# A change to a kernel

A Trainium2 kernel in Tile for eight cores. Each change is traced through the code before it is run; then its result is given, and at the end why.

## The inputs

From the reference program:

~~~python
D_MODEL = 1024
BATCH = 1
SEQ = 512
DEPTH = 1
N_META = 16
HGRN_HEADS = 8
HGRN_EXPAND = 128
HGRN_FDIM = HGRN_HEADS * HGRN_EXPAND
HGRN_VDIM = D_MODEL
HGRN_HEAD_V = HGRN_VDIM // HGRN_HEADS
CONV_DIM = D_MODEL
CONV_WIDTH = 3
D_FF = 2816
FFN_CONV_WIDTH = 3
CHUNK = 64
EPS = 1e-6
IN_SIZES = (HGRN_FDIM,
            HGRN_FDIM,
            HGRN_VDIM,
            HGRN_VDIM,
            CONV_DIM,
            CONV_DIM,
            CONV_DIM,
            D_MODEL,
            D_MODEL)
IN_TOTAL = sum(IN_SIZES)
kernel_name = "hgrn2_shortconv_gated_hybrid"
_drawn_inputs = setup_float32
def setup_float32(seed: int = 0) -> dict:
    key = jax.random.key(0)
    ks = jax.random.split(key, 16)
    f32 = jnp.float32
    nrm = lambda k, shape, s: jax.random.normal(k, shape, f32) * s
    return {
        "x": nrm(ks[0], (BATCH, SEQ, D_MODEL), 1.0),
        "meta_tokens": nrm(ks[1], (N_META, D_MODEL), 1.0),
        "lb_param": nrm(ks[2], (DEPTH + 1, HGRN_FDIM), 0.1),
        "attn_norm_w": 1.0 + nrm(ks[3], (DEPTH, D_MODEL), 0.02),
        "w_in": nrm(ks[4], (DEPTH, D_MODEL, IN_TOTAL), D_MODEL ** -0.5),
        "hgrn_norm_w": 1.0 + nrm(ks[5], (DEPTH, HGRN_HEAD_V), 0.02),
        "conv_w": nrm(ks[6], (DEPTH, CONV_WIDTH, CONV_DIM), CONV_WIDTH ** -0.5),
        "w_out": nrm(ks[7], (DEPTH, D_MODEL, D_MODEL), D_MODEL ** -0.5),
        "ffn_norm_w": 1.0 + nrm(ks[8], (DEPTH, D_MODEL), 0.02),
        "w_up": nrm(ks[9], (DEPTH, D_MODEL, 2 * D_FF), D_MODEL ** -0.5),
        "ffn_conv_w": nrm(ks[10], (DEPTH, FFN_CONV_WIDTH, D_FF), FFN_CONV_WIDTH ** -0.5),
        "ffn_conv_b": nrm(ks[11], (DEPTH, D_FF), 0.02),
        "w_down": nrm(ks[12], (DEPTH, D_FF, D_MODEL), D_FF ** -0.5),
        "final_norm_w": 1.0 + nrm(ks[13], (D_MODEL,), 0.02),
    }
def setup_float32(seed=0):
    import zlib
    import numpy as np
    out = dict(_drawn_inputs(seed))
    spreads = {}
    factors = {'lb_param': 8.0,
     'attn_norm_w': 2.991,
     'hgrn_norm_w': 31.369,
     'ffn_norm_w': 15.833,
     'ffn_conv_b': 21.591,
     'final_norm_w': 7.51}
    for name, (base, spread) in spreads.items():
        noise = np.random.default_rng([zlib.crc32(name.encode()), seed]).standard_normal(out[name].shape)
        drawn = base * np.exp(spread * noise) if base else spread * noise
        out[name] = __import__('jax').numpy.asarray(drawn.astype(out[name].dtype))
    for name, factor in factors.items():
        out[name] = (out[name] * factor).astype(out[name].dtype)
    return out
def setup_inputs():
    return {k: jnp.asarray(v).astype(jnp.bfloat16) for k, v in setup_float32(0).items()}
~~~

## The kernel

This version passes the check below. Parts that the changes do not touch are left out, as marked.

~~~python
import numpy as np
import ml_dtypes
from concourse import mybir
import concourse.bass as bass
BF = mybir.dt.bfloat16
F32 = mybir.dt.float32
A = mybir.AluOpType
AF = mybir.ActivationFunctionType
GROUPS = [list(range(8))]
EPS = 1e-6
AX = ("core_a", "core_b", "hbm")
T = 528
MT = 16
LEVELS = [1, 2, 4, 8, 16, 32, 64]
MASKED = [1, 2, 4, 8, 16, 32]
FFS = [128, 128, 96]
FOFF = [0, 128, 256]
def input_shard_spec():
    return {
        "lb_param": (None, AX),
        "conv_w": (None, None, AX),
        "ffn_conv_w": (None, None, AX),
        "ffn_conv_b": (None, AX),
        "w_down": (None, AX, None),
    }
# ... lines 26 to 29 left out
        left = (s % (2 * b)) < b
# ... lines 31 to 42 left out
    def __init__(self, root, chain):
        self._root, self._chain = root, chain
    def __getitem__(self, key):
        return Lazy(self._root, self._chain + [("__getitem__", (key,), {})])
    def rearrange(self, *a, **k):
        return Lazy(self._root, self._chain + [("rearrange", a, k)])
    def unsqueeze(self, *a):
        return Lazy(self._root, self._chain + [("unsqueeze", a, {})])
    def resolve(self):
        v = self._root.get()
        for name, a, k in self._chain:
            v = getattr(v, name)(*a, **k)
        return v
class PTile:
    def __init__(self, pool, tag, shape, dt):
        self.pool, self.tag, self.shape, self.dt = pool, tag, shape, dt
        self.tile, self.uses = None, 0
    def get(self):
        if self.tile is None:
            self.tile = self.pool.tile(self.shape, self.dt, name=self.tag)
        return self.tile
    def __getitem__(self, key):
        return Lazy(self, [("__getitem__", (key,), {})])
LAT = {"PE": 0.2, "ACT": 0.15, "DVE": 0.13, "POOL": 0.16, "SP": 2.2}
def _res(v):
    return v.resolve() if isinstance(v, Lazy) else v
class Sched:
    def __init__(self, nc, slots):
        self.nc, self.slots = nc, slots
        self.ops, self.acc = [], {}
        self.h = {"PE": nc.tensor, "ACT": nc.scalar, "DVE": nc.vector, "POOL": nc.gpsimd, "SP": nc.sync}
        self.avail = {}
        self.bias = 0.0
    @staticmethod
    def region(ap):
# ... lines 78 to 84 left out
        lo = hi = off % row
# ... lines 86 to 92 left out
        return ap.tensor.name, p0, p0 + int(pat[0][1]), lo, hi + 1
    def add(self, cands, reads, writes, lat=None):
        i = len(self.ops)
        deps = {}
        roots = set()
        for aps, isw in ((reads, False), (writes, True)):
            for ap in aps:
                if isinstance(ap, Lazy):
                    roots.add(ap._root)
                key, p0, p1, f0, f1 = self.region(ap)
                lst = self.acc.setdefault(key, [])
                for j, w, a0, a1, b0, b1 in lst:
                    if j != i and (w or isw) and a0 < p1 and p0 < a1 and b0 < f1 and f0 < b1:
                        kind = 2 if (w and not isw) else (1 if w else 0)
                        deps[j] = max(deps.get(j, 0), kind)
                lst.append((i, isw, p0, p1, f0, f1))
        for r in roots:
            r.uses += 1
        t0 = max([self.avail.get(self.region(a)[0], 0.0) for a in list(reads) + list(writes) if not isinstance(a, (Lazy, str))] + [0.0])
        self.ops.append(dict(c=cands, deps=deps, roots=roots, t0=t0, lat=lat, bias=self.bias))
        return i
    def run(self):
        ops = self.ops
# ... lines 116 to 120 left out
        def lat(j, eng, kind, eng2):
            if ops[j]["lat"] is not None and kind == 2:
                return ops[j]["lat"]
            if kind == 0:
                return 0.1
            if kind == 1 and eng == eng2:
                return 0.0
            return LAT[eng]
# ... lines 129 to 133 left out
        ready = [i for i in range(n) if ndep[i] == 0]
# ... lines 135 to 137 left out
        left, held = {}, {}
        order = []
        while ready:
            best = []
            for i in ready:
                o = ops[i]
                need = [r for r in o["roots"] if r not in left]
                ts = 0.0
                ok = True
                for r in need:
                    fl = slot_free[r.tag]
                    if not fl:
                        ok = False
                    else:
                        ts = max(ts, min(fl))
                if not ok:
                    continue
                b = None
                for c in o["c"]:
                    t = max(free[c[0]], o["t0"], ts)
                    for j, kind in o["deps"].items():
                        t = max(t, end[j] + lat(j, eng[j], kind, c[0]))
                    if b is None or t + c[1] < b[0] + b[1][1] - 1e-6:
                        b = (t, c)
                best.append((b[0], -prio[i] - o["bias"], i, b[1]))
            assert best, "no PSUM slot"
            tmin = min(best)[0]
            e0 = min(best)[3][0]
            cand = [x for x in best if x[3][0] == e0 and x[0] <= tmin + 0.06]
            t, _, i, c = min(cand, key=lambda x: (x[1], x[0]))
            ready.remove(i)
            o = ops[i]
            eng[i], end[i] = c[0], t + c[1]
            free[c[0]] = t + c[1]
            for r in o["roots"]:
                if r not in left:
                    fl = slot_free[r.tag]
                    fl.remove(min(fl))
                    left[r] = r.uses
                    held[r] = 0.0
                left[r] -= 1
                held[r] = max(held[r], end[i])
                if left[r] == 0:
                    slot_free[r.tag].append(held[r] + 0.15)
            order.append((t, len(order), i, c))
            for s, _ in succ[i]:
                ndep[s] -= 1
# ... lines 185 to 192 left out
def _isap(v):
    return isinstance(v, Lazy) or hasattr(v, "partition_size")
def _n(ap):
    f = 1
    for s, m in ap.ap[1:]:
        f *= int(m)
    return f
def _dur(eng, name, kw, n):
    aps = [v for v in kw.values() if _isap(v)]
    psum = any(isinstance(v, Lazy) for v in aps)
# ... lines 203 to 219 left out
class Eng:
    def __init__(self, sch, engs):
        self.sch, self.engs = sch, engs
    def __getattr__(self, name):
        def rec(*, r=(), w=(), n=None, dur=None, **kw):
            writes = [v for k, v in kw.items() if k in ("out", "accum_out") and _isap(v)] + list(w)
            reads = [v for k, v in kw.items() if k not in ("out", "accum_out") and _isap(v)] + list(r)
            if n is None:
                o = kw["out"]
                n = _n(o) if not isinstance(o, Lazy) else None
            def mk(e):
                def fn(h):
                    a = {k: _res(v) for k, v in kw.items()}
                    if e == "ACT" and name == "tensor_copy":
                        h.copy(a["out"], a["in_"])
                    elif name == "memset":
                        h.memset(a["out"], a["constant"])
                    else:
                        getattr(h, name)(**a)
                return fn
            self.sch.add([(e, dur if dur is not None else _dur(e, name, kw, n), mk(e)) for e in self.engs], reads, writes)
        return rec
class Pe:
    def __init__(self, sch):
        self.sch = sch
    def matmul(self, out, lhsT, rhs, cf=1.0, **kw):
        n = _n(rhs)
        f = cf * (4.0 if rhs.dtype == F32 else 1.0)
        self.sch.add([("PE", max(0.03, n * 0.00052 * f), lambda h: h.matmul(_res(out), lhsT=lhsT, rhs=rhs, **kw))], [lhsT, rhs], [out])
    def transpose(self, out, in_, ident):
        self.sch.add([("PE", 0.07, lambda h: h.transpose(_res(out), in_, ident))], [in_, ident], [out])
def kernel(tc, ins, outs):
    nc = tc.nc
    x_d, out_d = ins["x"][0], outs[0][0]
    table = _const_table()
    NCOL = table.shape[1]
    ctab = nc.inline_tensor(table, name="ctab")
    itab = nc.inline_tensor(np.eye(128, dtype=np.float32).astype(ml_dtypes.bfloat16), name="itab")
    pid_s = nc.sync.partition_id()
    with tc.sbuf_pool(name="sb", bufs=1) as pool, \
            tc.psum_pool(name="pS", bufs=6) as pS, tc.psum_pool(name="pO", bufs=2) as pO:
        sch = Sched(nc, {"ps": 6, "po": 2})
        V, S, G, P = Eng(sch, ["DVE"]), Eng(sch, ["ACT"]), Eng(sch, ["POOL"]), Pe(sch)
        AV, AG, DG = Eng(sch, ["ACT", "DVE"]), Eng(sch, ["ACT", "POOL"]), Eng(sch, ["POOL", "DVE"])
        def st(shape, dt, name):
            return pool.tile(shape, dt, name=name)
        def ps(shape, dt=F32):
            return PTile(pS, "ps", shape, dt)
        bus = [1.0]
        qt = {"SP": 0.0, "ACT": 0.0, "POOL": 0.0}
        def load(out, in_, eng="SP", bw=330e3):
            h = {"SP": nc.sync, "ACT": nc.scalar, "POOL": nc.gpsimd}[eng]
            with tc.manual_schedule():
                h.dma_start(out=out, in_=in_)
            sz = 2 * int(out.ap[0][1]) * _n(out)
            start = max(bus[0], qt[eng] + 1.1)
            qt[eng] += 0.5
            bus[0] = start + max(sz / bw, 0.01)
            sch.avail[out.tensor.name] = max(sch.avail.get(out.tensor.name, 0.0), bus[0] + 1.2)
        ident_t = st([128, 128], BF, "ident_t")
        xt = [st([128, 1024], BF, f"xt{a}") for a in range(4)]
# ... lines 281 to 284 left out
        frow = st([4, 384], BF, "frow")
        win = [st([128, 8, 128], BF, f"win{g}") for g in range(9)]
        wua = st([128, 8, 352], BF, "wua")
        wuv = st([128, 8, 352], BF, "wuv")
# ... lines 289 to 294 left out
        ones = st([128, 128], BF, "ones")
# ... lines 296 to 301 left out
        def load_w(g):
            load(win[g][:], w_d[:, :, bass.ds(pid_s * 128 + g * 1024, 128)], bw=180e3)
# ... lines 304 to 332 left out
        for m, sz in enumerate(FFS):
# ... lines 334 to 347 left out
        pw = pO.tile([128, 512], F32, name="po")
        NWARM = 9
# ... lines 350 to 358 left out
        para = st([128, 8], F32, "para")
        par = st([128, 14], F32, "par")
        parf = st([128, 12], F32, "parf")
        def params():
            pp = ps([128, 8], BF)
            P.transpose(pp[:], prowa[:], ident[0:8, 0:8])
            V.tensor_copy(out=para[:], in_=pp[:])
        lb = st([128, 1], F32, "lb")
        oml = st([128, 1], F32, "oml")
        dl = st([128, 1], F32, "dl")
        SIG = []
        def sigmoid(out, in_, **kw):
            S.activation(out=out, in_=in_, func=AF.Sigmoid, w=["sig%d" % len(SIG)], **kw)
            SIG.append("sig%d" % len(SIG))
        def params2():
            pp = ps([128, 14], BF)
            P.transpose(pp[:], prow[:], ident[0:14, 0:14])
            V.tensor_copy(out=par[:], in_=pp[:])
            V.tensor_tensor(out=dl[:], in0=par[:, 0:1], in1=par[:, 1:2], op=A.subtract)
            sigmoid(lb[:], dl[:])
            sigmoid(oml[:], dl[:], scale=-1.0)
        combA = st([128, 128], F32, "combA")
        combB = st([128, 128], F32, "combB")
        def params3():
            G.tensor_copy(out=combA[:], in_=cst[:, 512:640])
            G.tensor_copy(out=combB[:], in_=cst[:, 640:768])
            for m in range(3):
                pf_ = ps([128, 4], BF)
                P.transpose(pf_[:], frow[:, m * 128:(m + 1) * 128], ident[0:4, 0:4])
                V.tensor_copy(out=parf[:, m * 4:m * 4 + 4], in_=pf_[:])
        ss = [st([128, 1], F32, f"ss{i}") for i in range(5)]
        rs = [st([128, 1], F32, f"rs{i}") for i in range(5)]
        sqj = {e: st([128, 1024], BF, f"sqj{e}") for e in ("ACT", "DVE")}
        uT = {"A": st([128, 8, 272], BF, "uTA"), "B": st([128, 8, 256], BF, "uTB")}
        def square_sum(src, n, w, acc, wide, engs=("ACT", "DVE")):
            def act(h):
                h.activation(out=sqj["ACT"][0:n, 0:w], in_=_res(src), func=AF.Square, accum_out=acc)
            def dve(h):
                h.scalar_tensor_tensor(out=sqj["DVE"][0:n, 0:w], in0=src, scalar=1.0, in1=src, op0=A.mult, op1=A.mult, accum_out=acc)
            c = {"ACT": ("ACT", 0.19 + w * 0.000833, act), "DVE": ("DVE", 0.16 + w / 960, dve)}
            sch.add([c[e] for e in engs], [src], [acc])
        def stage0(src, n, g, t0, ci):
            a, b = ss[ci][0:n, :], rs[ci][0:n, :]
            square_sum(src, n, 1024, a, False)
            V.tensor_scalar(out=a, in0=a, scalar1=1.0 / 1024, scalar2=EPS, op0=A.mult, op1=A.add)
            G.tensor_tensor(out=b, in0=a, in1=mhalf[0:n, 0:1], op=A.pow)
            V.tensor_scalar(out=src, in0=src, scalar1=b, scalar2=None, op0=A.mult)
            pt = ps([128, 8, n], BF)
            for k in range(8):
                P.transpose(pt[:, k, :], src[:, k * 128:(k + 1) * 128], ident[0:n, 0:n])
            hk = 4 if n > 16 else 8
            for k0 in range(0, 8, hk):
                V.tensor_tensor(out=uT[g][:, k0:k0 + hk, t0:t0 + n], in0=pt[:, k0:k0 + hk, :], in1=para[:, k0:k0 + hk].unsqueeze(2).to_broadcast([128, hk, n]), op=A.mult)
        OFF = {"A": 16, "B": 0}
        W = {"A": 272, "B": 256}
        def proj(g, w, lo):
            n = W[g] - lo
            p = ps([128, n])
            for k in range(8):
                P.matmul(p[:], win[w][:, k, :], uT[g][:, k, lo:W[g]], start=(k == 0), stop=(k == 7))
            return p
        St = {}
        def fqv(g):
            n = W[g]
            o = OFF[g]
            sg = st([128, n], F32, f"sg{g}")
            f = st([128, n], F32, f"f{g}")
            kr = st([128, n], F32, f"kr{g}")
            k1 = st([128, n], BF, f"k1{g}")
            p = proj(g, 1, 0)
            sigmoid(sg[:], p[:])
            V.tensor_scalar(out=f[:], in0=sg[:], scalar1=oml[:], scalar2=lb[:], op0=A.mult, op1=A.add)
            V.tensor_scalar(out=kr[:], in0=f[:], scalar1=-1.0, scalar2=1.0, op0=A.mult, op1=A.add)
            G.tensor_copy(out=k1[:], in_=kr[:])
            lo = 14 if g == "A" else 0
            qsg = st([128, n - lo], F32, f"qsg{g}")
            qs = st([128, n - lo], BF, f"qs{g}")
            qf = st([128, 256], F32, f"qf{g}")
            p = proj(g, 0, lo)
            sigmoid(qsg[:], p[:])
            V.tensor_tensor(out=qs[:], in0=p[:], in1=qsg[:], op=A.mult)
            vt = st([128, 2, 128], BF, f"vt{g}")
            for a in range(2):
                pv = ps([128, 128])
                for k in range(8):
                    P.matmul(pv[:], uT[g][:, k, o + a * 128:o + (a + 1) * 128], win[2][:, k, :], start=(k == 0), stop=(k == 7))
                AV.tensor_copy(out=vt[:, a, :], in_=pv[:])
            if g == "A":
                vm = st([16, 128], BF, "vm")
                pvm = ps([16, 128])
                for k in range(8):
                    P.matmul(pvm[:], uT[g][:, k, 0:16], win[2][:, k, :], start=(k == 0), stop=(k == 7))
                AV.tensor_copy(out=vm[:], in_=pvm[:])
                St["vm"] = vm
            St[g] = dict(f=f, kr=kr, k1=k1, vt=vt, qs=qs, qf=qf, lo=lo)
        def lr(ap, b):
            v = ap.rearrange("p (n two b) -> p n two b", two=2, b=b)
            return v[:, :, 0, :], v[:, :, 1, :]
        def double(g, b, kr, qf, tot):
            n = 256 // (2 * b)
            tv = tot.rearrange("p (n two) -> p n two", two=2)
            kl, _ = lr(kr, b)
            _, qr = lr(qf[:], b)
            DG.tensor_tensor(out=kl, in0=kl, in1=tv[:, :, 1:2].to_broadcast([128, n, b]), op=A.mult)
            V.tensor_tensor(out=qr, in0=qr, in1=tv[:, :, 0:1].to_broadcast([128, n, b]), op=A.mult)
            t2 = st([128, n], F32, f"tot{g}{b}")
            V.tensor_tensor(out=t2[:].unsqueeze(2), in0=tv[:, :, 0:1], in1=tv[:, :, 1:2], op=A.mult)
            return t2[:, :]
        def hgrn(g):
            s = St[g]
            o, lo = OFF[g], s["lo"]
            fm = s["f"][:, o:o + 256]
            kr = s["kr"][:, o:o + 256]
            k1 = s["k1"][:, o:o + 256]
            q = s["qs"][:, o - lo:o - lo + 256]
            qf = s["qf"]
            vt = s["vt"]
            po = PTile(pO, "po", [128, 512], F32)
            s["po"] = po
            first = [True]
            def o_acc(out_ap, lhsT, rhs):
                P.matmul(out_ap, lhsT, rhs, start=first[0], stop=False, skip_group_check=True)
                first[0] = False
            pa = ps([128, 2, 128])
            for c in range(2):
                sl = slice(c * 128, (c + 1) * 128)
                P.matmul(pa[:, c, :], k1[:, sl], q[:, sl], start=True, stop=True)
            Ad = st([128, 2, 128], BF, f"Ad{g}")
            V.tensor_tensor(out=Ad[:], in0=pa[:], in1=ident.unsqueeze(1).to_broadcast([128, 2, 128]), op=A.mult)
            for c in range(2):
                o_acc(po[:, c * 128:(c + 1) * 128], vt[:, c, :], Ad[:, c, :])
            V.tensor_tensor(out=qf[:], in0=q, in1=fm, op=A.mult)
            if g == "A":
                f = s["f"]
                Rm = [st([128, 17], F32, f"Rm{i}") for i in range(2)]
                KM = [st([128, 16], BF, f"KM{i}") for i in range(2)]
                for i, ln in enumerate((16, 15)):
                    G.memset(out=Rm[i][:], constant=1.0)
                    G.memset(out=KM[i][:], constant=0.0)
                    V.tensor_tensor_scan(out=Rm[i][:, 0:ln][:, ::-1], data0=f[:, 0:ln][:, ::-1], data1=ones[:, 0:ln], initial=1.0, op0=A.mult, op1=A.mult)
                    V.tensor_tensor(out=KM[i][:, 0:ln], in0=s["kr"][:, 0:ln], in1=Rm[i][:, 1:ln + 1], op=A.mult)
                pm = ps([16, 2])
                P.matmul(pm[:, 0:1], KM[1][:], s["qs"][:, 0:1], start=True, stop=True, skip_group_check=True)
                P.matmul(pm[:, 1:2], KM[0][:], s["qs"][:, 1:2], start=True, stop=True, skip_group_check=True)
                Am = st([16, 2], BF, "Am")
                AV.tensor_copy(out=Am[:], in_=pm[:])
                o_acc(po[:, 256:258], St["vm"][:], Am[:])
                St["KM"] = KM
            tot = fm
            for b in LEVELS:
                kl, _ = lr(kr, b)
                _, qr = lr(qf[:], b)
                Qb = st([128, 2, 64], BF, f"Q{g}{b}")
                AG.tensor_copy(out=Qb[:].rearrange("p c (n b) -> p (c n) b", b=b), in_=qr)
                if b == 1:
                    Kb = k1
                elif b == 64:
                    Kb = st([128, 128], BF, f"K{g}{b}")
                    AG.tensor_copy(out=Kb[:].rearrange("p (c b) -> p c b", b=64), in_=kl)
                else:
                    kb_ = st([128, 256], BF, f"K{g}{b}")
                    G.memset(out=kb_[:], constant=0.0)
                    ko, _ = lr(kb_[:], b)
                    AG.tensor_copy(out=ko, in_=kl)
                    Kb = kb_[:, :]
                if b < 64:
                    pa = ps([128, 2, 64])
                    for c in range(2):
                        P.matmul(pa[:, c, :], Kb[:, c * 128:(c + 1) * 128], Qb[:, c, :], start=True, stop=True)
                    Ab = st([128, 2, 64], BF, f"A{g}{b}")
                    V.tensor_tensor(out=Ab[:], in0=pa[:], in1=mask[b].unsqueeze(1).to_broadcast([128, 2, 64]), op=A.mult)
                    vl = vt[:, :, :]
                else:
                    pa = ps([64, 2, 64])
                    for c in range(2):
                        P.matmul(pa[:, c, :], Kb[:, c * 64:(c + 1) * 64], Qb[:, c, :], start=True, stop=True)
                    Ab = st([64, 2, 64], BF, f"A{g}{b}")
                    AV.tensor_copy(out=Ab[:], in_=pa[:])
                    vl = vt[0:64, :, :]
                for c in range(2):
                    ov = po[:, c * 128:(c + 1) * 128].rearrange("p (n two b) -> p n two b", two=2, b=b)[:, :, 1, :]
                    o_acc(ov, vl[:, c, :], Ab[:, c, :])
                tot = double(g, b, kr, qf, tot)
            Q128 = st([128, 128], BF, f"Q128{g}")
            K128 = st([128, 128], BF, f"K128{g}")
            AG.tensor_copy(out=Q128[:], in_=qf[:, 128:256])
            AG.tensor_copy(out=K128[:], in_=kr[:, 0:128])
            pa = ps([128, 128])
            P.matmul(pa[:], K128[:], Q128[:], start=True, stop=True)
            A128 = st([128, 128], BF, f"A128{g}")
            AV.tensor_copy(out=A128[:], in_=pa[:])
            o_acc(po[:, 128:256], vt[:, 0, :], A128[:])
            tot = double(g, 128, kr, qf, tot)
            Q256 = st([128, 256], BF, f"Q256{g}")
            AV.tensor_copy(out=Q256[:], in_=qf[:])
            if g == "A":
                pa = ps([16, 256])
                P.matmul(pa[:], St["KM"][0][:], Q256[:], start=True, stop=True)
                AM = st([16, 256], BF, "AMA")
                AV.tensor_copy(out=AM[:], in_=pa[:])
                o_acc(po[:, 0:256], St["vm"][:], AM[:])
                K256 = st([128, 256], BF, "K256")
                G.tensor_copy(out=K256[:], in_=kr)
                KMB = st([128, 16], BF, "KMB")
                V.tensor_scalar(out=KMB[:], in0=St["KM"][0][:], scalar1=tot, scalar2=None, op0=A.mult)
                St["K256"], St["KMB"] = K256, KMB
            else:
                A256 = st([128, 2, 256], BF, "A256")
                for c in range(2):
                    pa = ps([128, 256])
                    P.matmul(pa[:], St["K256"][:, c * 128:(c + 1) * 128], Q256[:], start=True, stop=True)
                    AV.tensor_copy(out=A256[:, c], in_=pa[:])
                pa = ps([16, 256])
                P.matmul(pa[:], St["KMB"][:], Q256[:], start=True, stop=True)
                AM = st([16, 256], BF, "AMB")
                AV.tensor_copy(out=AM[:], in_=pa[:])
                for c in range(2):
                    o_acc(po[:, 0:256], St["A"]["vt"][:, c, :], A256[:, c, :])
                o_acc(po[:, 0:256], St["vm"][:], AM[:])
        cx = st([128, T + 2], F32, "cx")
        nc.vector.memset(cx[:, 0:2], 0.0)
        def convbranch(g):
            base = 0 if g == "A" else 272
            lo = 12 if g == "A" else 0
            n = W[g] - lo
            cb = st([128, n], F32, f"cb{g}")
            p = proj(g, 5, lo)
            S.tensor_copy(out=cb[:], in_=p[:])
            p = proj(g, 6, lo)
            V.tensor_tensor(out=cx[:, base + lo + 2:base + W[g] + 2], in0=p[:], in1=cb[:], op=A.mult)
            lo = St[g]["lo"]
            n = W[g] - lo
            cv = st([128, n], F32, f"cv{g}")
            t0 = base + lo
            V.tensor_scalar(out=cv[:], in0=cx[:, t0 + 2:t0 + 2 + n], scalar1=par[:, 4:5], scalar2=None, op0=A.mult)
            V.scalar_tensor_tensor(out=cv[:], in0=cx[:, t0 + 1:t0 + 1 + n], scalar=par[:, 3:4], in1=cv[:], op0=A.mult, op1=A.add)
            V.scalar_tensor_tensor(out=cv[:], in0=cx[:, t0:t0 + n], scalar=par[:, 2:3], in1=cv[:], op0=A.mult, op1=A.add)
            yb = st([128, n], F32, f"yb{g}")
            p = proj(g, 4, lo)
            V.tensor_tensor(out=yb[:], in0=p[:], in1=cv[:], op=A.mult)
            St[g]["yb"] = yb
        def gates(g):
            lo = St[g]["lo"]
            n = W[g] - lo
            g1 = st([128, n], F32, f"g1{g}")
            g2 = st([128, n], F32, f"g2{g}")
            ga = st([128, n], F32, f"ga{g}")
            gb = st([128, n], F32, f"gb{g}")
            p = proj(g, 3, lo)
            sigmoid(g1[:], p[:])
            V.tensor_tensor(out=g2[:], in0=p[:], in1=g1[:], op=A.mult)
            p = proj(g, 7, lo)
            sigmoid(ga[:], p[:])
            V.scalar_tensor_tensor(out=g2[:], in0=g2[:], scalar=par[:, 5:6], in1=ga[:], op0=A.mult, op1=A.mult)
            p = proj(g, 8, lo)
            sigmoid(gb[:], p[:])
            yb = St[g]["yb"]
            DG.tensor_tensor(out=yb[:], in0=yb[:], in1=gb[:], op=A.mult)
            St[g]["gate"] = g2
        def coll(cc, sems, out_, in_, lat, **kw):
            def fn(h):
                recv = sems.pop(0)
                inc = cc.remote_dma_broadcast_einops(out_, in_, remote_sem=recv, **kw)
                cc.wait_inc(recv, inc, acquire=[out_])
            sch.add([("POOL", 0.15, fn)], [in_], [out_], lat=lat)
        def post(g, C):
            s = St[g]
            po, yb, gate = s["po"], s["yb"], s["gate"]
            h = 2 if g == "A" else 0
            n = 256 + h
            osq = st([128, n], BF, f"osq{g}")
            S.activation(out=osq[:], in_=po[:, 0:n], func=AF.Square)
            og = st([128, n], F32, f"og{g}")
            V.tensor_tensor(out=og[:, 0:256], in0=po[:, 0:256], in1=gate[:, h:n], op=A.mult)
            if h:
                V.tensor_tensor(out=og[:, 256:258], in0=po[:, 256:258], in1=gate[:, 0:2], op=A.mult)
            nch = 3 if h else 2
            starts = [0, 128, 130]
            pms = ps([128, nch])
            for c in range(nch):
                P.matmul(pms[:, c:c + 1], osq[:, starts[c]:starts[c] + 128], oavg[:], start=True, stop=True, skip_group_check=True)
            ms = st([128, nch], F32, f"ms{g}")
            ro = st([128, nch], F32, f"ro{g}")
            V.tensor_scalar(out=ms[:], in0=pms[:], scalar1=EPS, scalar2=None, op0=A.add)
            G.tensor_tensor(out=ro[:], in0=ms[:], in1=mhalf[:, 0:nch], op=A.pow)
            dg = st([128, n], BF, f"dg{g}")
            pb = ps([128, n])
            for c in range(nch):
                w = 128 if c < 2 else 2
                V.tensor_scalar(out=dg[:, c * 128:c * 128 + w], in0=ident[:, 128 - w:128], scalar1=ro[:, c:c + 1], scalar2=None, op0=A.mult)
                P.matmul(pb[:, c * 128:c * 128 + w], ones[:], dg[:, c * 128:c * 128 + w], start=True, stop=True, skip_group_check=True)
            V.tensor_tensor(out=og[:], in0=og[:], in1=pb[:], op=A.mult)
            mg = st([128, 8, 32 + h], BF, f"mg{g}")
            V.tensor_tensor(out=mg[:, :, 0:32], in0=og[:, 0:256].rearrange("p (s t) -> p s t", t=32), in1=yb[:, h:n].rearrange("p (s t) -> p s t", t=32), op=A.add)
            if h:
                V.tensor_tensor(out=mg[:, :, 32:34], in0=og[:, 256:258].unsqueeze(1).to_broadcast([128, 8, 2]), in1=yb[:, 0:2].unsqueeze(1).to_broadcast([128, 8, 2]), op=A.add)
            coll(*C, mT[g][:, :, 0:32 + h], mg[:], 1.0, rearrange="R p S f -> S p R f")
        hr = {}
        def rownorm(src, nq, accname):
            w = 512 if nq == 2 else 256
            comb = combA if nq == 2 else combB
            s2 = st([128, 1], F32, f"s2{accname}")
            s3 = st([128, 1], F32, f"s3{accname}")
            r2 = st([128, 1], F32, f"r2{accname}")
            square_sum(src, 128, w, s2[:], True)
            pc = ps([128, 1])
            P.matmul(pc[:], comb[:], s2[:], start=True, stop=True)
            V.tensor_scalar(out=s3[:], in0=pc[:], scalar1=EPS, scalar2=None, op0=A.add)
            G.tensor_tensor(out=r2[:], in0=s3[:], in1=mhalf[:, 0:1], op=A.pow)
            return r2
        def wout(g, C):
            nq = 2 if g == "A" else 4
            M = 128 // nq
            w = 1024 // nq
            xr = xrA if g == "A" else xrB
            ph = ps([128, w])
            for k in range(8):
                for q in range(nq):
                    P.matmul(ph[q * M:(q + 1) * M, :], mT[g][:, k, :], wo[k // 4][:, k % 4, q * w:(q + 1) * w], cf=1.0 / nq, start=(k == 0), stop=(k == 7), skip_group_check=True)
            h = st([128, w], F32, f"hr{g}")
            hr[g] = h
            V.tensor_tensor(out=h[:], in0=ph[:], in1=xr[:], op=A.add)
            r2 = rownorm(h[:], nq, "w" + g)
            us = st([128, w], BF, f"us{g}")
            V.tensor_scalar(out=us[:], in0=h[:], scalar1=r2[:], scalar2=None, op0=A.mult)
            nj = w // 128
            ntok = 34 if g == "A" else 32
            u2 = st([128, 8, ntok], BF, f"u2{g}")
            pt = ps([128, nj, 128], BF)
            for j in range(nj):
                P.transpose(pt[:, j, :], us[:, j * 128:(j + 1) * 128], ident)
            for q in range(nq):
                V.tensor_tensor(
                    out=u2[:, q * nj:(q + 1) * nj, :],
                    in0=pt[:, :, q * M:q * M + ntok],
                    in1=par[:, 6 + q * nj:6 + (q + 1) * nj].unsqueeze(2).to_broadcast([128, nj, ntok]), op=A.mult)
            coll(*C, uF[g][:], u2[:], 2.4, repeat="R p k f -> S p R k f")
        apad = [st([128, 514], F32, f"ap{m}") for m in range(3)]
        act = {(g, m): st([128, 256], BF, f"act{g}{m}") for g in "AB" for m in range(3)}
        sil = st([128, 1], F32, "sil")
        def silu_table():
            sch.add([("ACT", 1.4, lambda h: h.activation(out=sil[:], in_=ones[:, 0:1], func=AF.Silu))], list(SIG), [sil[:]])
        def up(g):
            t0 = 2 if g == "A" else 258
            acs = []
            for m, sz in enumerate(FFS):
                ao = FOFF[m]
                ap_ = apad[m]
                pa = ps([sz, 256])
                for k in range(8):
                    P.matmul(pa[:].rearrange("p (r t) -> p r t", t=32), wua[:, k, ao:ao + sz], uF[g][:, :, k, 0:32], start=(k == 0), stop=(k == 7))
                if g == "A":
                    ph_ = ps([sz, 2])
                    for k in range(8):
                        P.matmul(ph_[:], wua[:, k, ao:ao + sz], uF[g][:, 0, k, 32:34], start=(k == 0), stop=(k == 7))
                    AV.tensor_copy(out=ap_[0:sz, 0:2], in_=ph_[:])
                S.tensor_copy(out=ap_[0:sz, t0:t0 + 256], in_=pa[:])
                ac = st([128, 256], F32, f"ac{g}{m}")
                acs.append(ac)
                S.activation(out=ac[0:sz, :], in_=pa[:], func=AF.Identity, scale=parf[0:sz, m * 4 + 2:m * 4 + 3], bias=parf[0:sz, m * 4 + 3:m * 4 + 4])
                V.scalar_tensor_tensor(out=ac[0:sz, :], in0=ap_[0:sz, t0 - 1:t0 + 255], scalar=parf[0:sz, m * 4 + 1:m * 4 + 2], in1=ac[0:sz, :], op0=A.mult, op1=A.add)
                V.scalar_tensor_tensor(out=ac[0:sz, :], in0=ap_[0:sz, t0 - 2:t0 + 254], scalar=parf[0:sz, m * 4:m * 4 + 1], in1=ac[0:sz, :], op0=A.mult, op1=A.add)
                S.activation(out=ac[0:sz, :], in_=ac[0:sz, :], func=AF.Silu, r=[sil[0:sz, :]])
            for m, sz in enumerate(FFS):
                ao = FOFF[m]
                pv = ps([sz, 256])
                for k in range(8):
                    P.matmul(pv[:].rearrange("p (r t) -> p r t", t=32), wuv[:, k, ao:ao + sz], uF[g][:, :, k, 0:32], start=(k == 0), stop=(k == 7))
                nat = lambda a_: a_.rearrange("p (s i j) -> p s i j", i=2, j=16)
                V.tensor_tensor(out=act[g, m][0:sz, :].rearrange("p (i s j) -> p s i j", i=2, j=16), in0=nat(pv[:]), in1=nat(acs[m][0:sz, :]), op=A.mult)
        def down(g, C):
            for i in range(2):
                part = st([128, 1024], BF, f"part{g}{i}")
                for n in range(2):
                    pd = ps([128, 512])
                    for m, sz in enumerate(FFS):
                        P.matmul(pd[:], act[g, m][0:sz, i * 128:(i + 1) * 128], wdn[m][0:sz, n * 512:(n + 1) * 512], start=(m == 0), stop=(m == 2))
                    AV.tensor_copy(out=part[:, n * 512:(n + 1) * 512], in_=pd[:])
                coll(*C, rcv[g, i][:], part[:], 1.7, rearrange="R (S j) c -> S (R j) c")
        def final(g, C):
            nq = 2 if g == "A" else 4
            M = 128 // nq
            w = 1024 // nq
            pf = ps([128, w])
            for i in range(2):
                for q in range(nq):
                    P.matmul(pf[q * M:(q + 1) * M, :], sel[i][:, 0:M], rcv[g, i][:, q * w:(q + 1) * w], cf=1.0 / nq, start=(i == 0), stop=(i == 1), skip_group_check=True)
            yo = st([128, w], F32, f"yo{g}")
            V.tensor_tensor(out=yo[:], in0=pf[:], in1=hr[g][:], op=A.add)
            r3 = rownorm(yo[:], nq, "f" + g)
            yf = st([128, w], BF, f"yf{g}")
            fn = fnA if g == "A" else fnB
            def store(dst, src):
                sch.add([("SP", 0.4, lambda h: h.dma_start(out=dst, in_=src))], [src], ["out"])
            if g == "A":
                V.scalar_tensor_tensor(out=yf[:], in0=yo[:], scalar=r3[:], in1=fn[:], op0=A.mult, op1=A.mult)
                for n in range(2):
                    coll(*C, yaA[n][:], yf[n * 64:n * 64 + 32, :], 1.7, repeat="R p c -> S p R c")
                    store(out_d[0:256, n * 512:(n + 1) * 512].rearrange("(r p) c -> p r c", p=32), yaA[n][:])
            else:
                V.scalar_tensor_tensor(out=yf[:], in0=yo[:], scalar=r3[:], in1=fn[:], op0=A.mult, op1=A.mult)
                coll(*C, yaB[:], yf[:], 2.4, repeat="R p c -> S p R c")
                for q in range(4):
                    store(out_d[256:512, q * 256:(q + 1) * 256].rearrange("(r p) c -> p r c", p=32), yaB[q * 32:(q + 1) * 32])
        with tc.collective(replica_groups=GROUPS,
                           shared_outs=[mT["A"][:], mT["B"][:], uF["A"][:], uF["B"][:]] + [r[:] for r in rcv.values()] + [yaA_[:], yaB[:]],
                           sems=11) as cc:
            C = (cc, list(cc.sems))
            params()
            stage0(xm[:, :], 16, "A", 0, 4)
            stage0(xt[0][:, :], 128, "A", 16, 0)
            stage0(xt[1][:, :], 128, "A", 144, 1)
            params2()
            fqv("A")
            stage0(xt[2][:, :], 128, "B", 0, 2)
            stage0(xt[3][:, :], 128, "B", 128, 3)
            hgrn("A")
            convbranch("A")
            gates("A")
            post("A", C)
            fqv("B")
            hgrn("B")
            convbranch("B")
            gates("B")
            post("B", C)
            silu_table()
            params3()
            wout("A", C)
            up("A")
            wout("B", C)
            down("A", C)
            up("B")
            final("A", C)
            down("B", C)
            final("B", C)
            with tc.manual_schedule():
                sch.run()
~~~

## The check

Each version is built for the chip and then run in the instruction-level simulator with its race detector on. The run must end, and the outputs must be finite and agree with the reference within bounds. A version can fail by a data race, a semaphore race, a deadlock, NaN or inf, wrong values, a read of memory that it has not written, or a refusal by the build. The simulator fills memory that was never written with NaN and refuses most reads of bytes that still belong to an earlier tile. Tile gives a tile its slot at its first write; tiles of one tag take their slots in the order in which the code first writes them, while other ready work may be reordered; a deadlock over slots is found when the kernel is built.

## Change 1, to the kernel above

~~~diff
--- before.py
+++ after.py
@@ -257,14 +257,16 @@
     itab = nc.inline_tensor(np.eye(128, dtype=np.float32).astype(ml_dtypes.bfloat16), name="itab")
     pid_s = nc.sync.partition_id()
     with tc.sbuf_pool(name="sb", bufs=1) as pool, \
-            tc.psum_pool(name="pS", bufs=6) as pS, tc.psum_pool(name="pO", bufs=2) as pO:
-        sch = Sched(nc, {"ps": 6, "po": 2})
+            tc.psum_pool(name="pS", bufs=4) as pS, tc.psum_pool(name="pH", bufs=2) as pH, tc.psum_pool(name="pO", bufs=2) as pO:
+        sch = Sched(nc, {"ps": 4, "pa": 2, "po": 2})
         V, S, G, P = Eng(sch, ["DVE"]), Eng(sch, ["ACT"]), Eng(sch, ["POOL"]), Pe(sch)
         AV, AG, DG = Eng(sch, ["ACT", "DVE"]), Eng(sch, ["ACT", "POOL"]), Eng(sch, ["POOL", "DVE"])
         def st(shape, dt, name):
             return pool.tile(shape, dt, name=name)
         def ps(shape, dt=F32):
             return PTile(pS, "ps", shape, dt)
+        def pah(shape, dt=F32):
+            return PTile(pH, "pa", shape, dt)
         bus = [1.0]
         qt = {"SP": 0.0, "ACT": 0.0, "POOL": 0.0}
         def load(out, in_, eng="SP", bw=330e3):
@@ -459,7 +461,7 @@
             tv = tot.rearrange("p (n two) -> p n two", two=2)
             kl, _ = lr(kr, b)
             _, qr = lr(qf[:], b)
-            DG.tensor_tensor(out=kl, in0=kl, in1=tv[:, :, 1:2].to_broadcast([128, n, b]), op=A.mult)
+            G.tensor_tensor(out=kl, in0=kl, in1=tv[:, :, 1:2].to_broadcast([128, n, b]), op=A.mult)
             V.tensor_tensor(out=qr, in0=qr, in1=tv[:, :, 0:1].to_broadcast([128, n, b]), op=A.mult)
             t2 = st([128, n], F32, f"tot{g}{b}")
             V.tensor_tensor(out=t2[:].unsqueeze(2), in0=tv[:, :, 0:1], in1=tv[:, :, 1:2], op=A.mult)
@@ -479,7 +481,7 @@
             def o_acc(out_ap, lhsT, rhs):
                 P.matmul(out_ap, lhsT, rhs, start=first[0], stop=False, skip_group_check=True)
                 first[0] = False
-            pa = ps([128, 2, 128])
+            pa = pah([128, 2, 128])
             for c in range(2):
                 sl = slice(c * 128, (c + 1) * 128)
                 P.matmul(pa[:, c, :], k1[:, sl], q[:, sl], start=True, stop=True)
@@ -493,11 +495,11 @@
                 Rm = [st([128, 17], F32, f"Rm{i}") for i in range(2)]
                 KM = [st([128, 16], BF, f"KM{i}") for i in range(2)]
                 for i, ln in enumerate((16, 15)):
-                    G.memset(out=Rm[i][:], constant=1.0)
-                    G.memset(out=KM[i][:], constant=0.0)
+                    nc.vector.memset(Rm[i][:], 1.0)
+                    nc.vector.memset(KM[i][:], 0.0)
                     V.tensor_tensor_scan(out=Rm[i][:, 0:ln][:, ::-1], data0=f[:, 0:ln][:, ::-1], data1=ones[:, 0:ln], initial=1.0, op0=A.mult, op1=A.mult)
                     V.tensor_tensor(out=KM[i][:, 0:ln], in0=s["kr"][:, 0:ln], in1=Rm[i][:, 1:ln + 1], op=A.mult)
-                pm = ps([16, 2])
+                pm = pah([16, 2])
                 P.matmul(pm[:, 0:1], KM[1][:], s["qs"][:, 0:1], start=True, stop=True, skip_group_check=True)
                 P.matmul(pm[:, 1:2], KM[0][:], s["qs"][:, 1:2], start=True, stop=True, skip_group_check=True)
                 Am = st([16, 2], BF, "Am")
@@ -509,27 +511,27 @@
                 kl, _ = lr(kr, b)
                 _, qr = lr(qf[:], b)
                 Qb = st([128, 2, 64], BF, f"Q{g}{b}")
-                AG.tensor_copy(out=Qb[:].rearrange("p c (n b) -> p (c n) b", b=b), in_=qr)
+                S.tensor_copy(out=Qb[:].rearrange("p c (n b) -> p (c n) b", b=b), in_=qr)
                 if b == 1:
                     Kb = k1
                 elif b == 64:
                     Kb = st([128, 128], BF, f"K{g}{b}")
-                    AG.tensor_copy(out=Kb[:].rearrange("p (c b) -> p c b", b=64), in_=kl)
+                    S.tensor_copy(out=Kb[:].rearrange("p (c b) -> p c b", b=64), in_=kl)
                 else:
                     kb_ = st([128, 256], BF, f"K{g}{b}")
-                    G.memset(out=kb_[:], constant=0.0)
+                    nc.vector.memset(kb_[:], 0.0)
                     ko, _ = lr(kb_[:], b)
-                    AG.tensor_copy(out=ko, in_=kl)
+                    S.tensor_copy(out=ko, in_=kl)
                     Kb = kb_[:, :]
                 if b < 64:
-                    pa = ps([128, 2, 64])
+                    pa = pah([128, 2, 64])
                     for c in range(2):
                         P.matmul(pa[:, c, :], Kb[:, c * 128:(c + 1) * 128], Qb[:, c, :], start=True, stop=True)
                     Ab = st([128, 2, 64], BF, f"A{g}{b}")
                     V.tensor_tensor(out=Ab[:], in0=pa[:], in1=mask[b].unsqueeze(1).to_broadcast([128, 2, 64]), op=A.mult)
                     vl = vt[:, :, :]
                 else:
-                    pa = ps([64, 2, 64])
+                    pa = pah([64, 2, 64])
                     for c in range(2):
                         P.matmul(pa[:, c, :], Kb[:, c * 64:(c + 1) * 64], Qb[:, c, :], start=True, stop=True)
                     Ab = st([64, 2, 64], BF, f"A{g}{b}")
@@ -543,7 +545,7 @@
             K128 = st([128, 128], BF, f"K128{g}")
             AG.tensor_copy(out=Q128[:], in_=qf[:, 128:256])
             AG.tensor_copy(out=K128[:], in_=kr[:, 0:128])
-            pa = ps([128, 128])
+            pa = pah([128, 128])
             P.matmul(pa[:], K128[:], Q128[:], start=True, stop=True)
             A128 = st([128, 128], BF, f"A128{g}")
             AV.tensor_copy(out=A128[:], in_=pa[:])
@@ -552,7 +554,7 @@
             Q256 = st([128, 256], BF, f"Q256{g}")
             AV.tensor_copy(out=Q256[:], in_=qf[:])
             if g == "A":
-                pa = ps([16, 256])
+                pa = pah([16, 256])
                 P.matmul(pa[:], St["KM"][0][:], Q256[:], start=True, stop=True)
                 AM = st([16, 256], BF, "AMA")
                 AV.tensor_copy(out=AM[:], in_=pa[:])
@@ -565,10 +567,10 @@
             else:
                 A256 = st([128, 2, 256], BF, "A256")
                 for c in range(2):
-                    pa = ps([128, 256])
+                    pa = pah([128, 256])
                     P.matmul(pa[:], St["K256"][:, c * 128:(c + 1) * 128], Q256[:], start=True, stop=True)
                     AV.tensor_copy(out=A256[:, c], in_=pa[:])
-                pa = ps([16, 256])
+                pa = pah([16, 256])
                 P.matmul(pa[:], St["KMB"][:], Q256[:], start=True, stop=True)
                 AM = st([16, 256], BF, "AMB")
                 AV.tensor_copy(out=AM[:], in_=pa[:])
@@ -590,7 +592,7 @@
             n = W[g] - lo
             cv = st([128, n], F32, f"cv{g}")
             t0 = base + lo
-            V.tensor_scalar(out=cv[:], in0=cx[:, t0 + 2:t0 + 2 + n], scalar1=par[:, 4:5], scalar2=None, op0=A.mult)
+            S.activation(out=cv[:], in_=cx[:, t0 + 2:t0 + 2 + n], func=AF.Copy, scale=par[:, 4:5])
             V.scalar_tensor_tensor(out=cv[:], in0=cx[:, t0 + 1:t0 + 1 + n], scalar=par[:, 3:4], in1=cv[:], op0=A.mult, op1=A.add)
             V.scalar_tensor_tensor(out=cv[:], in0=cx[:, t0:t0 + n], scalar=par[:, 2:3], in1=cv[:], op0=A.mult, op1=A.add)
             yb = st([128, n], F32, f"yb{g}")
@@ -764,18 +766,23 @@
                            shared_outs=[mT["A"][:], mT["B"][:], uF["A"][:], uF["B"][:]] + [r[:] for r in rcv.values()] + [yaA_[:], yaB[:]],
                            sems=11) as cc:
             C = (cc, list(cc.sems))
+            A_, B_ = 15.0, 0.0
+            sch.bias = A_
             params()
             stage0(xm[:, :], 16, "A", 0, 4)
             stage0(xt[0][:, :], 128, "A", 16, 0)
             stage0(xt[1][:, :], 128, "A", 144, 1)
             params2()
             fqv("A")
+            sch.bias = B_
             stage0(xt[2][:, :], 128, "B", 0, 2)
             stage0(xt[3][:, :], 128, "B", 128, 3)
+            sch.bias = A_
             hgrn("A")
             convbranch("A")
             gates("A")
             post("A", C)
+            sch.bias = B_
             fqv("B")
             hgrn("B")
             convbranch("B")
@@ -783,10 +790,12 @@
             post("B", C)
             silu_table()
             params3()
+            sch.bias = A_
             wout("A", C)
             up("A")
+            down("A", C)
+            sch.bias = B_
             wout("B", C)
-            down("A", C)
             up("B")
             final("A", C)
             down("B", C)
~~~

### Trace

1. The hunks in order.
- Pools: `pS` drops from 6 to 4 slots, a new `pH` has 2 under tag "pa", and `pO` keeps 2. The `Sched` slot table becomes `{"ps": 4, "pa": 2, "po": 2}`, and a helper `pah` is added.
- `double`: the `kl` multiply moves from POOL or DVE to POOL only.
- `hgrn`: every `pa` and `pm` moves from `ps` to `pah`. The memsets of `Rm`, `KM` and `kb_` become direct `nc.vector.memset` calls. The level copies into `Qb`, `K…64` and `ko` become ACT only.
- `convbranch`: the first `cv` write becomes an ACT `AF.Copy` with `scale=par[:, 4:5]`.
- Body: `sch.bias` switches between 15.0 and 0.0, and `down("A", C)` is recorded before `wout("B", C)`.

2. PSUM space. 4 + 2 + 2 = 8 slots. The largest "ps" tile is `pt`, [128, 8, 128] in bf16, 2048 bytes. The largest "pa" tile is [128, 256] in fp32 (also [128, 2, 128]), 1024 bytes, padded to one bank. The Trainium skill gives 8 banks of 2 KiB per partition, so the pools fill PSUM exactly. `pw` sits in `pO` as before, its slots unchanged.

3. Is the tag found? `PTile(pH, "pa", …)` calls `pool.tile(..., name="pa")`, and the scheduler looks up `slot_free[r.tag]`; the constructor table has "pa": 2. The initialisation of `slot_free` is left out, but the table carries the key.

4. Can two "pa" slots lock? Level b=1 takes `pa`, runs two matmuls, and the DVE mask multiply reads it; nothing between first and last use needs another PSUM tile. Middle level b=8: `Kb` and `Qb` come from SBUF, then the same pattern. Last, in "B": two [128, 256] tiles, each emptied by `AV.tensor_copy(out=A256[:, c], …)`, then the [16, 256] one. `pm` takes its slot when `KM[1]` is ready and waits for `KM[0]`, which depends only on `f`, `kr` and `Rm`. So every holder of "pa" can finish by itself.

5. Can four "ps" slots lock at `assert best, "no PSUM slot"`? Some holders do wait on others. The tile of `proj(g, 4, lo)` waits for `cv`, hence for projections 5 and 6. `pb` waits for `og`, hence for gate projections. `pv` in `up` waits for `acs[m]`, whose Silu reads `sil`, which follows every entry of `SIG`, group B's gates included.
The worst case is three `pv` of A, leaving one slot for B's remaining projections. That needs A's `uF` to arrive before B's sigmoids run. `uF["A"]` follows the eight-step `hgrn("A")`, `post` with latency 1.0, `wout` and a transfer with latency 2.4. In those gaps PE is idle, and the list scheduler issues whatever starts earliest: `tmin = min(best)[0]`. The bias decides only among ops within `tmin + 0.06` on one engine, so it cannot hold an idle PE back from B's projections.
A projection costs 8 × 256 × 0.00052, about 1.06, so B's nine fit long before. The exact order depends on left-out load times; the printed lines show a possible lock, none followed to completion.

6. Does "ps" emission agree with Tile's slots? A `PTile` gets its tile at its first emitted use through `resolve()`, and the scheduler frees a slot only when `left[r] == 0`, after scheduling the last use. So at most four "ps" tiles are live at any point of the emitted stream.

7. Direct memsets. `nc.vector.memset(kb_[:], 0.0)` is issued while `hgrn` records; `sch.run()` emits every recorded op later. So the zeros are first in the traced order, and the later `S.tensor_copy(out=ko, in_=kl)` is a write after it that Tile's own dependency tracking orders across DVE and ACT. `Sched` has no entry for the memset, but needs none for correctness.
The matmul reads `Kb[:, c * 128:(c + 1) * 128]`: right halves are zeros, left halves `kl`. Each `kb_` has its own name `K{g}{b}`, so no buffer is shared between levels or groups. `Rm` and `KM` likewise: for ln=15, `Rm[1][:, 1:16]` reads column 15, which the memset set to 1.0, and `KM[1]` column 15 keeps 0.0.

8. Moving `kl` to POOL. Inputs are `kr` and `tot` in SBUF, output `kr`; none is in PSUM. At b=2 `tot` is `t2` from DVE. `Qb` and `Kb` copies read `qr` and `kl` before `double` rewrites them, and `add` records the read-then-write dependency. ACT copies are SBUF to SBUF, with `h.copy` selected for "ACT". These close.

9. `AF.Copy` with a pointer scale. `rec` counts `scale` among reads because it is an AP and not "out", so `par` is waited for. The Trainium skill's ScalarE page states func(scale · in + bias), with scale as an immediate or a [128,1] pointer. `par[:, 4:5]` is fp32 [128, 1], and no bias is passed. For A the read is cx[:, 16:274], inside the 14:274 written by the multiply; for B it is 274:530, wholly written. The result is the same product in fp32, and the two in-place DVE steps follow through the recorded dependency on `cv`.

10. Is `po` accumulation still ordered? `first[0]` is consumed at recording, so the Ad matmul of c=0 has start=True. Bias is constant within one `hgrn` call, so it adds nothing between them; `region` for a Lazy is partly left out. The order of `o_acc` calls is untouched.

11. Recording `down("A")` earlier. It reads `act["A", m]` and `wdn`, and writes `part` and `rcv["A", i]`; `wout("B")` touches `mT["B"]`, `hrB`, `uF["B"]`. They share none. `up("A")` still precedes `up("B")`, so `apad` columns 256 and 257 are recorded as A's writes before B's reads. `silu_table` is still recorded after both groups' sigmoids.

12. Semaphores. `sems.pop(0)` runs when an op is emitted, so a changed POOL order only renumbers. The count is 2 (post) + 2 (wout) + 4 (down) + 3 (final) = 11, matching `sems=11`. Every core has the same program, so numbers agree, and no two transfers write the same bytes of a shared output.

13. Weighing. No certain fault was found. The main residual risk is a "ps" lock from four slots with cross-waiting holders (step 5), possible only under an unfavourable order; next comes the builder's acceptance of Copy with a pointer scale. The riskiest new access is the ACT write of `ko` over the early memset, closed by `nc.vector.memset(kb_[:], 0.0)` standing before `sch.run()` in traced order. The forecast is a pass.

Verdict before the run: it passes the check (chance of passing: 82 in 100).

### Result

The version was refused by the build.

~~~text
AssertionError: no PSUM slot
~~~

## Trying a fix

The message comes from `assert best, "no PSUM slot"`: every ready op needed a new tile whose tag had no free slot. It names no tag. "pa" holders finish alone and "po" has two tiles for two slots, so "ps" is left, cut from 6 to 4. Step 5 saw cross-waits but ruled a lock out. Projection 6 waits for `cb` from projection 5, and 4 waits for `cv` from both. Tiles 6 and 4 of A and B fill four slots, leaving none for 5; which mixture occurs likely depends on left-out load times. The repair tried here is to stop younger tiles from taking the last slot. Since dependencies run backward, reserving it for the oldest ungranted tile of its tag covers every such wait within the eight banks.

~~~diff
--- before.py
+++ after.py
@@ -137,6 +137,15 @@
         slot_free = {k: [0.0] * v for k, v in self.slots.items()}
         left, held = {}, {}
+        pend = {}
+        for rec_op in ops:
+            for r in rec_op["roots"]:
+                tiles = pend.setdefault(r.tag, [])
+                if r not in tiles:
+                    tiles.append(r)
         order = []
         while ready:
+            for tiles in pend.values():
+                while tiles and tiles[0] in left:
+                    tiles.pop(0)
             best = []
             for i in ready:
@@ -147,5 +156,5 @@
                 for r in need:
                     fl = slot_free[r.tag]
-                    if not fl:
+                    if not fl or (len(fl) == 1 and r is not pend[r.tag][0]):
                         ok = False
                     else:
~~~

The earliest recorded op not yet issued has all its dependencies met. If it needs a tile, that tile is the oldest ungranted one of its tag, and the tile that took the last slot before it can finish without it. So `best` cannot become empty. Slot counts and the total of eight banks stay. New emission orders are covered by recorded dependencies. What remains is a fault hidden behind the assertion, such as `AF.Copy` with a pointer scale or the early memsets. Chance of passing: 85 in 100.

The patched version passed the check.

The pass confirms that the reservation lets this schedule run to its end; it does not show which tiles filled "ps", and the version was not run on a chip. It cures the fault: a younger tile now waits while only one slot is free, in "pa" too. In "po", with two tiles for two slots, the added test never holds a tile back. The cause's "ruled a lock out" overstates step 5, which ends with "a possible lock, none followed to completion".

## Why change 1 failed

The rule comes from the code: a slot returns only when `left[r] == 0`, and a greedy scheduler that hands it to any ready tile can fill the pool with tiles whose last readers wait for other tiles of the same tag. Before the change, six "ps" slots and an unbiased order kept this schedule clear of that state; no printed rule excluded it.

On a chip. The build refuses this version, so no program exists and nothing reaches a chip.

The trace in hindsight. Step 5 found the waits of projection 4 on `cv` and of `pv` in `up` on `acs[m]`, then discounted them by timing: "B's nine fit long before". It missed that `pa` in `up` waits for `pf_` through `parf`, and that `acs[m]` in A waits for `ph_`, which is a "ps" tile too. It counted "three `pv` of A, leaving one slot" and never put `proj(g, 4, lo)` of B, named in the same step, into that last slot; 3 + 1 = 4 fills the pool.

It also took an idle PE as protection. A list scheduler that issues whatever can start earliest also takes slots early for tiles that cannot yet be emptied. Step 5 is right that the bias decides only within `tmin + 0.06`, but when PE is the bottleneck, ready PE ops whose inputs and slots are available by then tie at `free[c[0]]`, fall within `tmin + 0.06`, and are picked by `-prio[i] - o["bias"]`.

Nothing in the scheduler of the failing version reserved a slot for the op that a holder waits for; the patched version keeps the last slot of each tag for that tag's oldest ungranted tile. Step 6 checked only agreement with Tile's slots, and step 13 ranked the lock as a residual risk. Step 2's count of eight banks, step 4's finding on "pa" and step 12's count of eleven semaphores hold.

To carry over. When a change shrinks a slot pool under a greedy list scheduler, list every tile whose last reader waits for another tile of the same tag, and count whether such holders together can fill the pool; estimated durations do not close a cycle that the dependencies allow.
